# A change to a kernel

A Trainium2 kernel in raw Bass. Each change is traced through the code before it is run; then its result is given, and at the end why.

## The inputs

From the reference program:

~~~python
D_MODEL = 1024
BATCH = 1
SEQ = 1024
DEPTH = 2
DEC_BATCH = 8
DEC_SEQ = 4
PAST_LEN = 256
PAGE_SIZE = 128
NSA_HEADS = 8
NSA_KV_HEADS = 2
HEAD_DIM = 64
NSA_WIDTH = NSA_HEADS * HEAD_DIM
NSA_HG = NSA_HEADS // NSA_KV_HEADS
CMP_BLOCK = 32
CMP_HIDDEN = 2 * HEAD_DIM
SEL_BLOCK = 64
TOP_N = 16
WINDOW = 512
Q_BLOCK = 128
FORCE_BONUS = 1.0e4
ROPE_THETA = 10000.0
SSD_HEADS = 16
SSD_HEAD_DIM = 64
SSD_INNER = SSD_HEADS * SSD_HEAD_DIM
SSD_GROUPS = 2
SSD_STATE = 128
SSD_CONV = 4
SSD_CONV_CH = SSD_INNER + 2 * SSD_GROUPS * SSD_STATE
SSD_CHUNK = 64
GLA_HEADS = 4
GLA_DK = 128
GLA_DV = 256
GLA_KEY_WIDTH = GLA_HEADS * GLA_DK
GLA_VAL_WIDTH = GLA_HEADS * GLA_DV
GLA_GATE_RANK = 16
GLA_TAU = 16.0
GLA_CHUNK = 32
N_EVEN = (DEPTH + 1) // 2
N_ODD = DEPTH // 2
EVEN_SPLIT = [NSA_WIDTH, 3 * NSA_HEADS, 6 * NSA_KV_HEADS * HEAD_DIM, NSA_WIDTH,
              SSD_INNER, SSD_CONV_CH, SSD_HEADS]
EVEN_IN = sum(EVEN_SPLIT)
MIX_EVEN = NSA_WIDTH + SSD_INNER
F32 = jnp.float32
~~~

The reference program's inputs, by name, type and shape:

~~~text
x_prompt: float32 [1, 1024, 1024]
x_sample: float32 [8, 4, 1024]
c_prompt: float32 [1, 1024]
c_sample: float32 [8, 1024]
cache_nsa: float32 [1, 20, 128, 4, 2, 64]
cache_nsa_win: float32 [1, 8, 256, 2, 2, 64]
state_ssd_conv: float32 [1, 8, 3, 1536]
state_ssd: float32 [1, 8, 16, 64, 128]
state_gla: float32 [1, 8, 4, 128, 256]
page_table: int32 [8, 2]
norm_w: float32 [2, 1024]
w_mod: float32 [2, 1024, 3072]
b_mod: float32 [2, 3072]
w_in_even: float32 [1, 1024, 4392]
w_out_even: float32 [1, 1536, 1024]
nsa_cmp_pe: float32 [1, 2, 32, 64]
nsa_cmp_w1: float32 [1, 2, 2048, 128]
nsa_cmp_w2: float32 [1, 2, 128, 64]
ssd_conv_w: float32 [1, 4, 1536]
ssd_conv_b: float32 [1, 1536]
ssd_dt_bias: float32 [1, 16]
ssd_a_log: float32 [1, 16]
ssd_d: float32 [1, 16]
ssd_norm_w: float32 [1, 1024]
w_in_odd: float32 [1, 1024, 3088]
gla_w_gate2: float32 [1, 16, 512]
gla_b_gate: float32 [1, 512]
gla_norm_w: float32 [1, 256]
w_out_odd: float32 [1, 1024, 1024]
final_norm_w: float32 [1024]
~~~

## The kernel

This version passes the check below. Parts that the changes do not touch are left out, as marked.

~~~python
from contextlib import ExitStack
import numpy as np
import concourse.bass as bass
from concourse import mybir
F32 = mybir.dt.float32
BF16 = mybir.dt.bfloat16
I32 = mybir.dt.int32
ALU = mybir.AluOpType
ACT = mybir.ActivationFunctionType
AX = mybir.AxisListType
P = 128
D = 1024
KD = D // P
TP = 1024
# ... lines 15 to 17 left out
NTP = TP // P
NT = NTP + 1
PAST = 256
# ... lines 21 to 23 left out
H, G, HD = 8, 2, 64
HG = H // G
CB = 32
NCP = TP // CB
NCS = PAST // CB
# ... lines 29 to 33 left out
LH, LK, LV = 4, 128, 256
# ... lines 35 to 37 left out
SCALE = HD ** -0.5
# ... lines 39 to 44 left out
NKEY = TP + DB * PAST
# ... lines 46 to 54 left out
B_COLS = {"ident": (0, 128), "causal": (128, 256), "old": (256, 384), "cmp": (384, 384 + 8 * NCP),
          "new": (384 + 8 * NCP, 384 + 8 * NCP + 64), "later": (704, 832), "laterb": (832, 864)}
B_WIDTH = 864
def shape_constants():
# ... lines 59 to 68 left out
    same = t32[:, None] // DS == t32[None, :] // DS
# ... lines 70 to 75 left out
    g = (p // (HG * DS)) % G
    put(f, F_COLS, "own", g[:, None] == np.arange(G)[None, :])
# ... lines 78 to 82 left out
    ce = (np.arange(NCP) + 1) * CB - 1
    put(b, B_COLS, "cmp", np.where(ce[None, None, :] <= q, 0, NEG).reshape(P, NTP * NCP))
    rb, rt = p // (H * DS), p % DS
# ... lines 86 to 90 left out
    half = HD // 2
    inv = np.float32(10000.0) ** (-np.arange(half, dtype=np.float32) / np.float32(half))
# ... lines 93 to 103 left out
def new_sem(nc, name):
    BLOCK_SEMS.append(nc.alloc_semaphore(name))
    return BLOCK_SEMS[-1]
# ... lines 107 to 114 left out
def mm(nc, out, lhsT, rhs, start, stop):
    return nc.tensor.matmul(out, lhsT, rhs, start=start, stop=stop, skip_group_check=True)
def make_link(eng, sem, count):
    def link(ins):
        count[0] += 1
        ins.then_inc(sem, 1)
        eng.wait_ge(sem, count[0])
# ... lines 122 to 132 left out
def mod_products(nc, e, buf, b):
    for half in range(2):
        for k in range(KD):
            last = mm(nc, e.ps[0:9, b + half, :], e.cT[:, k, :], buf[:, k, half * 512:(half + 1) * 512], k == 0, k == KD - 1)
    return last
def mod_turn(nc, e, mrow, b, at):
    for f in range(KD):
        last = nc.tensor.transpose(e.ps[:, b, at + 9 * f:at + 9 * (f + 1)], mrow[:, f * P:(f + 1) * P], e.ident[0:9, 0:9])
    return last
def mod_finish(nc, e, link, l, kind, b, at):
    s = VEC["b_mod"][0] + 24 * l + 8 * kind
    out = e.mod[:, l, 8 * kind:8 * kind + 8, :]
    link(nc.vector.tensor_tensor(out, e.ps[:, b, at:at + 72].rearrange("p (f c) -> p f c", c=9), e.vec[:, s:s + 8][:, :, None].broadcast_to([P, 8, 9]), ALU.add))
# ... lines 146 to 151 left out
def block_load(nc, e, xT, hT):
    with ExitStack() as ctx:
# ... lines 154 to 161 left out
        masks_ready = new_sem(nc, "masks_ready")
        consts_in, c_in, vec_in = new_sem(nc, "consts_in"), new_sem(nc, "c_in"), new_sem(nc, "vec_in")
        x_in = [new_sem(nc, f"x_in{i}") for i in range(3)]
        wmod_in = [new_sem(nc, f"w_mod_in{i}") for i in range(2)]
        xt_done, xt_copied = new_sem(nc, "x_transposed"), new_sem(nc, "x_T_copied")
        cv_done, c_ready = new_sem(nc, "c_vec_transposed"), new_sem(nc, "c_T_ready")
        mod_done, mod_rows, mod_turned = new_sem(nc, "mod_done"), new_sem(nc, "mod_rows_ready"), new_sem(nc, "mod_turned")
        mod_taken = new_sem(nc, "mod_taken")
        xT_saved = new_sem(nc, "x_T_saved")
        NG = NT * 2
        with nc.Block() as block:
# ... lines 173 to 205 left out
            def _(pe):
# ... lines 207 to 214 left out
                for g in range(NG):
                    m, half = g // 2, g % 2
                    r = rows(m)
                    if half == 0:
# ... lines 219 to 221 left out
                    for j in range(4):
                        k = 4 * half + j
# ... lines 224 to 248 left out
            def _(dve):
# ... lines 250 to 260 left out
                for i in range(2):
                    dve.wait_ge(mod_turned, i + 1)
                    mod_finish(nc, e, link, 0, i, 4, 0)
                    dve.sem_inc(mod_taken, 1)
# ... lines 265 to 267 left out
def block_norm(nc, e, xT, hT, l, name, scratch, save=False):
    with ExitStack() as ctx:
# ... lines 270 to 272 left out
        squared, summed, root, rooted = (new_sem(nc, f"{name}_{s}") for s in ("squared", "summed", "root_in", "rooted"))
        normed, ones_set = new_sem(nc, f"{name}_normed"), new_sem(nc, f"{name}_ones_set")
        saved = new_sem(nc, f"{name}_x_saved")
# ... lines 276 to 324 left out
def block_attn_proj(nc, e, hT, A):
    cols = ATTN_COLS
    with ExitStack() as ctx:
        def sb(name, shape, dt=F32):
            return ctx.enter_context(nc.sbuf_tensor(name, shape, dt))
        w, w_in = e.w_attn, e.w_attn_in
        qrot8 = sb("q_rotated_samples", [P, 512])
        rope = sb("rope_table", [P, 2, NT, HD])
        t1, t2 = sb("rope_t1", [P, 2, 512]), sb("rope_t2", [P, 2, 512])
        per = sb("pe_rows", [2 * CB, 2, HD])
        rope_in = new_sem(nc, "rope_in")
        proj_done, q_freed, kv_freed = (new_sem(nc, s) for s in ("attn_proj_done", "q_bank_freed", "kv_bank_freed"))
        rot_mult, rot_done = new_sem(nc, "rope_mult"), new_sem(nc, "rope_done")
        tr_done, tr_act, tr_dve = (new_sem(nc, s) for s in ("attn_transposed", "attn_T_copied_act", "attn_T_copied_dve"))
        rows_out, pe_ready = e.stored["kv_rows"], new_sem(nc, "pe_T_ready")
# ... lines 340 to 346 left out
        with nc.Block() as block:
# ... lines 348 to 370 left out
            def _(pe):
# ... lines 372 to 381 left out
                def turn(i, source):
# ... lines 383 to 387 left out
                    for j in range(4):
                        s = source(m, r, j)
                        b, at = (4 + i % 2, j) if i < NT or j < 2 else (6 + i % 2, j - 2)
                        last = nc.tensor.transpose(e.ps[:, b, at * P:at * P + r], s, e.ident[0:r, 0:r])
# ... lines 392 to 404 left out
            def _(act):
# ... lines 406 to 410 left out
                for m in range(NT):
                    act.wait_ge(tr_done, m + 1)
                    r = rows(m)
                    nc.scalar.copy(A.QT[:, :, m * P:m * P + r], e.ps[:, 4 + m % 2, :].rearrange("p (j t) -> p j t", j=4)[:, :, 0:r]).then_inc(tr_act, 1)
# ... lines 415 to 418 left out
                for m in range(NT):
                    i, r = NT + m, rows(m)
                    act.wait_ge(tr_done, i + 1)
                    at = m * P if m < NTP else NKEY
                    nc.scalar.copy(A.KT[:, :, at:at + r], e.ps[:, 6 + i % 2, 0:256].rearrange("p (j t) -> p j t", j=2)[:, :, 0:r]).then_inc(tr_act, 1)
            @block.vector
            def _(dve):
                n = [0]
                def rotate(src, m, heads):
# ... lines 428 to 431 left out
                    shape = [r, a, b, HD]
                    v1 = t1[0:r, i % 2, 0:a * b * HD].rearrange("p (a b d) -> p a b d", a=a, b=b)
                    v2 = t2[0:r, i % 2, 0:a * b * HD].rearrange("p (a b d) -> p a b d", a=a, b=b)
# ... lines 435 to 446 left out
                for m in range(NT):
                    dve.wait_ge(proj_done, m + 1)
                    rotate(e.ps[0:rows(m), m % 4, :].rearrange("p (g a d) -> p g a d", g=G, a=HG), m, (G, HG))
                    dve.wait_ge(rot_mult, m + 1)
                    dve.sem_inc(q_freed, 1)
# ... lines 452 to 466 left out
            def _(pool):
                for i in range(3 * NT):
                    m, r = i % NT, rows(i % NT)
                    pool.wait_ge(rot_mult, i + 1)
                    if i < NT:
                        out = qrot(m)[0:r, :].rearrange("p (a g d) -> p g a d", a=HG, g=G)
                        a, b = G, HG
# ... lines 474 to 479 left out
                    v1 = t1[0:r, i % 2, 0:a * b * HD].rearrange("p (a b d) -> p a b d", a=a, b=b)
                    v2 = t2[0:r, i % 2, 0:a * b * HD].rearrange("p (a b d) -> p a b d", a=a, b=b)
                    nc.gpsimd.tensor_tensor(out, v1, v2, ALU.add).then_inc(rot_done, 1)
    end_block(nc)
def block_past(nc, e, A):
    NP = DB * NPG
    with ExitStack() as ctx:
        def sb(name, shape, dt=F32):
            return ctx.enter_context(nc.sbuf_tensor(name, shape, dt))
        page = sb("page_rows", [P, 4, 768])
        w1, w2 = sb("cmp_w1", [P, 2, CB // 2, 2 * HD]), sb("cmp_w2", [P, 2, HD])
        hid = sb("cmp_hidden", [P, 2, G, NKEY // CB])
        pt = sb("page_numbers", [1, NP], I32)
        pt_in, w2_in = new_sem(nc, "page_table_in"), new_sem(nc, "cmp_w2_in")
        w1_in, w1_used = [new_sem(nc, f"cmp_w1_in{i}") for i in range(2)], new_sem(nc, "cmp_w1_used")
        page_in = [new_sem(nc, f"page_in{i}") for i in range(4)]
        vpast_in = new_sem(nc, "v_past_in")
        tr_done, tr_act, tr_dve = (new_sem(nc, s) for s in ("page_transposed", "page_T_copied_act", "page_T_copied_dve"))
        hid_ready, cmp_done, zeroed = (new_sem(nc, s) for s in ("cmp_hidden_ready", "cmp_done", "v_cmp_zeroed"))
        with nc.Block() as block:
            @block.sync
            def _(sp):
                def load_w1(n):
                    w1v = e.nsa_cmp_w1[0, n // 2].rearrange("(c d) h -> d c h", d=HD)[:, (n % 2) * CB // 2:(n % 2 + 1) * CB // 2, :]
                    for g in range(G):
                        sp.dma_start(w1[g * HD:(g + 1) * HD, n % 2], w1v).then_inc(w1_in[n % 2], 16)
# ... lines 506 to 526 left out
            def _(pe):
                for i in range(NP):
# ... lines 529 to 532 left out
                    for j in range(4):
                        s = (0, 128, 256, 512)[j]
                        at = j % 2 * P
                        last = nc.tensor.transpose(e.ps[:, i % 2 + 2 * (j // 2), at:at + P], page[:, i % 4, s:s + P], e.ident)
# ... lines 537 to 539 left out
                for v in range(2):
                    for c in range(CB):
# ... lines 542 to 544 left out
                        for g in range(G):
                            last = mm(nc, e.ps[:, 2 + 2 * v + g, 0:NKEY // CB], w1[g * HD:(g + 1) * HD, n % 2, c % 16, :],
                                      A.cmpT[g * HD:(g + 1) * HD, v, c:NKEY:CB], c == 0, c == CB - 1)
# ... lines 548 to 551 left out
                for g in range(G):
                    mm(nc, e.ps[g * HD:(g + 1) * HD, 6, 0:NKEY // CB], w2[:, 0, :], hid[:, 0, g, :], True, True)
                for g in range(G):
                    for h in range(HG):
                        mm(nc, e.ps[h * 32:(h + 1) * 32, 7, g * HD:(g + 1) * HD], hid[:, 1, g, 0:NCP], w2[:, 1, :], True, True)
                for b in range(DB):
                    for g in range(G):
                        at = (b % 4) * P + g * HD
                        last = mm(nc, e.ps[0:NCS, b // 4, at:at + HD], hid[:, 1, g, NCP + b * NCS:NCP + (b + 1) * NCS], w2[:, 1, :], True, True)
                last.then_inc(cmp_done, 1)
            @block.scalar
            def _(act):
                for i in range(NP):
                    act.wait_ge(tr_done, i + 1)
                    nc.scalar.copy(A.KT[:, :, TP + i * P:TP + (i + 1) * P], e.ps[:, 2 + i % 2, 0:256].rearrange("p (j t) -> p j t", j=2)).then_inc(tr_act, 1)
# ... lines 567 to 573 left out
            def _(dve):
# ... lines 575 to 582 left out
                nc.vector.tensor_copy(A.kccT[:, :], e.ps[:, 6, 0:NKEY // CB])
                for h in range(HG):
                    nc.vector.tensor_copy(A.vcd[h * 32:(h + 1) * 32, :, h * HD:(h + 1) * HD],
                                          e.ps[h * 32:(h + 1) * 32, 7, 0:128].rearrange("p (g d) -> p g d", g=G))
# ... lines 587 to 589 left out
def block_attn_samples(nc, e, A):
    NK = PAST + TS
    with ExitStack() as ctx:
        def sb(name, shape, dt=F32):
            return ctx.enter_context(nc.sbuf_tensor(name, shape, dt))
        QS = sb("q_block_diagonal", [P, DB, G, HG * DS])
# ... lines 596 to 598 left out
        grow, coef = sb("gate_rows", [P, 2, 3]), sb("coef_samples", [P, 2, 3, G])
        acc = sb("acc_samples", [P, 2, HD])
        zeroed, q_ready, s_done, neg_ready, p_ready = (new_sem(nc, "smp_" + s) for s in ("q_zeroed", "q_ready", "scores", "neg_max", "p_ready"))
        pt_done, pt_ready, o_done, acc_done, g_in, o_out = (new_sem(nc, "smp_" + s) for s in ("p_turned", "p_T_ready", "o_done", "acc", "gates_in", "o_saved"))
        with nc.Block() as block:
            @block.sync
            def _(sp):
# ... lines 606 to 610 left out
                for f in range(2):
                    sp.wait_ge(acc_done, f + 1)
                    for b in range(4):
                        dst = e.o_save.rearrange("(b t) (h d) -> b h t d", t=DS, d=HD)[4 * f + b]
# ... lines 615 to 622 left out
            def _(pe):
                pe.wait_ge(q_ready, 1)
                for f in range(2):
                    lrows = QS[:, 4 * f:4 * f + 4, :, :].rearrange("p b g r -> p (b g r)")
                    for br in range(2):
                        for b in range(4):
                            at = TP + (4 * f + b) * PAST
                            mm(nc, e.ps[32 * b:32 * (b + 1), 4 * f + br, 0:PAST], lrows[:, 32 * b:32 * (b + 1)], A.KT[:, br, at:at + PAST], True, True)
                        mm(nc, e.ps[:, 4 * f + br, PAST:NK], lrows, A.KT[:, br, NKEY:NKEY + TS], True, False)
                        last = mm(nc, e.ps[:, 4 * f + br, PAST:NK], e.identb, e.B["new"][:, f * TS:(f + 1) * TS], False, True)
                    for b in range(4):
                        at = NCP + (4 * f + b) * NCS
                        last = mm(nc, e.ps[32 * b:32 * (b + 1), 4 * f, NK:NK + NCS], lrows[:, 32 * b:32 * (b + 1)], A.kccT[:, at:at + NCS], True, True)
                    last.then_inc(s_done, 1)
# ... lines 637 to 639 left out
                        for j, (s, n) in enumerate(((0, P), (P, P), (PAST, TS))):
                            nc.tensor.transpose(e.ps[0:n, 4 * f + 2 + br, j * P:(j + 1) * P], p[:, f, br, s:s + n], e.ident)
                    nc.tensor.transpose(e.ps[0:NCS, 4 * f + 2, 384:512], pc[:, f, :], e.ident).then_inc(pt_done, 1)
                for f in range(2):
                    pe.wait_ge(pt_ready, f + 1)
                    for b in range(4):
                        mm(nc, e.ps[32 * b:32 * (b + 1), 4 * f + 1, 0:P], pcT[:, f, 32 * b:32 * (b + 1)], A.vcs[:, 4 * f + b, :], True, True)
                    for br in range(2):
                        out = e.ps[:, 4 * f + 1, (br + 1) * P:(br + 2) * P]
                        mm(nc, out, pT[0:TS, f, br, PAST:384], A.kvrow[0:TS, NTP, (384, 640)[br]:(512, 768)[br]], True, False)
                        for b in range(4):
                            for n in range(NPG):
                                last = mm(nc, out[32 * b:32 * (b + 1)], pT[:, f, br, n * P + 32 * b:n * P + 32 * (b + 1)],
                                          A.vpast[:, (4 * f + b) * NPG + n, br * P:(br + 1) * P], False, n == NPG - 1)
                    last.then_inc(o_done, 1)
            @block.scalar
            def _(act):
                for f in range(2):
                    act.wait_ge(neg_ready, f + 1)
                    for br in range(2):
                        nc.scalar.activation(p[:, f, br, :], e.ps[:, 4 * f + br, 0:NK], ACT.Exp, bias=neg[:, f, br + 1:br + 2], scale=SCALE,
                                             accum_out=den[:, f, br + 1:br + 2])
                    nc.scalar.activation(pc[:, f, :], e.ps[:, 4 * f, NK:NK + NCS], ACT.Exp, bias=neg[:, f, 0:1], scale=SCALE,
                                         accum_out=den[:, f, 0:1]).then_inc(p_ready, 1)
            @block.vector
            def _(dve):
                link = make_link(dve, e.dve_step, e.dve_n)
                dve.wait_ge(zeroed, 1)
                for g in range(G):
                    last = nc.vector.tensor_copy(QS[g * HD:(g + 1) * HD, :, g, :].rearrange("p b (h t) -> p b h t", t=DS),
                                                 A.QT[g * HD:(g + 1) * HD, :, TP:T].rearrange("p h (b t) -> p b h t", t=DS))
                last.then_inc(q_ready, 1)
                for f in range(2):
                    dve.wait_ge(s_done, f + 1)
                    nc.vector.tensor_reduce(mx[:, f, 0:1], e.ps[:, 4 * f, NK:NK + NCS], AX.X, ALU.max)
                    nc.vector.tensor_reduce(mx[:, f, 1:2], e.ps[:, 4 * f, 0:NK], AX.X, ALU.max)
                    link(nc.vector.tensor_reduce(mx[:, f, 2:3], e.ps[:, 4 * f + 1, 0:NK], AX.X, ALU.max))
                    nc.vector.tensor_scalar(neg[:, f, :], mx[:, f, :], -SCALE, None, ALU.mult).then_inc(neg_ready, 1)
                for f in range(2):
                    dve.wait_ge(pt_done, f + 1)
                    for br in range(2):
                        nc.vector.tensor_copy(pT[:, f, br, 0:PAST], e.ps[:, 4 * f + 2 + br, 0:PAST])
                        nc.vector.tensor_copy(pT[0:TS, f, br, PAST:384], e.ps[0:TS, 4 * f + 2 + br, PAST:384])
                    nc.vector.tensor_copy(pcT[:, f, :], e.ps[0:NCS, 4 * f + 2, 384:512]).then_inc(pt_ready, 1)
                dve.wait_ge(g_in, 16 * 24)
                link(nc.vector.reciprocal(den[:, :, :], den[:, :, :]))
                link(nc.vector.tensor_tensor(den[:, :, :], den[:, :, :], grow[:, :, :], ALU.mult))
                for f in range(2):
                    for g in range(G):
                        last = nc.vector.tensor_scalar(coef[:, f, :, g], den[:, f, :], e.F["own"][:, g:g + 1], None, ALU.mult)
                link(last)
                for f in range(2):
                    dve.wait_ge(o_done, f + 1)
                    for i in range(3 * G):
                        br, g = i // G, i % G
                        o = e.ps[:, 4 * f + 1, br * P + g * HD:br * P + (g + 1) * HD]
                        if i == 0:
                            last = nc.vector.tensor_scalar(acc[:, f, :], o, coef[:, f, br, g:g + 1], None, ALU.mult)
                        else:
                            last = nc.vector.scalar_tensor_tensor(acc[:, f, :], o, coef[:, f, br, g:g + 1], acc[:, f, :], ALU.mult, ALU.add)
                        if i < 3 * G - 1:
                            link(last)
                    last.then_inc(acc_done, 1)
    end_block(nc)
def attention_items():
    items = []
    for i in range(NT):
        items.append(("z", i, 0, 0))
        if i < NTP:
            items.append(("cmp", i, 0, 0))
        if i:
            items.append(("fin", i - 1, 0, 0))
        if i < NTP:
            items += [("att", i, h, br) for h in range(H) for br in range(2)]
    items.append(("fin", NT - 1, 0, 0))
    return items
def block_attn_prompt(nc, e, A):
    items = attention_items()
    with ExitStack() as ctx:
        def sb(name, shape, dt=F32):
# ... lines 720 to 731 stand in the diff
            blocks = {"z": 0, "cmp": 2, "fin": 4, "att": i + 1 - lo}[kind]
            plan.append((s, a, g, v, lo, blocks))
            s += kind != "fin"
            a += kind in ("cmp", "att")
            g += -(-blocks // 4)
            v += kind in ("cmp", "att")
        groups = lambda n: [(plan[n][2] + x, 4 * x, min(4, plan[n][5] - 4 * x)) for x in range(-(-plan[n][5] // 4))]
        def wait_turned_copied(eng, g):
            eng.wait_ge((pt_dve, pt_act)[g % 2], g // 2 + 1)
        def wait_scores_taken(eng, s):
            eng.wait_ge(p_ready, s + 1)
        def copy_group(eng, copy, n, parity, sem):
            kind, i, h, br = items[n]
            for g, b0, nb in groups(n):
                if g % 2 != parity:
                    continue
                eng.wait_ge(t_done, g + 1)
                if kind == "fin":
                    r = rows(i)
                    src = e.ps[:, 4 + g % 2, :].rearrange("p (j t) -> p j t", j=4)[:, :, 0:r]
                    copy(A.oT[:, :, i * P:i * P + r], src).then_inc(sem, 1)
                else:
                    copy(pT[:, g % 4, 0:nb * P], e.ps[:, 4 + g % 2, 0:nb * P]).then_inc(sem, 1)
        with nc.Block() as block:
            @block.sync
            def _(sp):
                sp.dma_start(w[:, :, :], e.w_in_even[0, :, E_ZA:E_ZB].rearrange("(k p) n -> p k n", p=P)).then_inc(w_in, 16)
            @block.tensor
            def _(pe):
                def scores(n):
                    kind, i, h, br = items[n]
                    s, _, _, _, lo, blocks = plan[n]
                    if kind == "fin":
                        return
                    if s >= 2:
                        wait_scores_taken(pe, s - 2)
                    r, two = rows(i), 2 * (s % 2)
                    if kind == "z":
                        if i == 0:
                            pe.wait_ge(w_in, 16)
# ... lines 772 to 791 stand in the diff
                    last.then_inc(s_done, 1)
                def turn(n):
                    kind, i, h, br = items[n]
                    s = plan[n][0]
                    if kind == "z":
                        return
                    if kind == "fin":
                        pe.wait_ge(acc_ready, i + 1)
                    else:
                        wait_scores_taken(pe, s)
                    r = rows(i)
                    for g, b0, nb in groups(n):
                        if g >= 2:
                            wait_turned_copied(pe, g - 2)
                        for j in range(nb):
                            src = acc[0:r, i % 2, j * P:(j + 1) * P] if kind == "fin" else p[:, s % 2, (b0 + j) * P:(b0 + j + 1) * P]
                            last = nc.tensor.transpose(e.ps[:, 4 + g % 2, j * P:j * P + r], src, e.ident[0:r, 0:r])
                        last.then_inc(t_done, 1)
                def values(n):
                    kind, i, h, br = items[n]
                    _, _, _, v, lo, blocks = plan[n]
                    if kind in ("z", "fin"):
                        return
                    if kind == "cmp" and i:
                        pe.wait_ge(o_scaled, i)
                    if kind == "att" and h == 0 and br == 0:
                        pe.wait_ge(cmp_taken, i + 1)
                    for g, b0, nb in groups(n):
                        wait_turned_copied(pe, g)
                        for j in range(nb):
                            pt = pT[:, g % 4, j * P:(j + 1) * P]
                            if kind == "cmp":
                                last = mm(nc, e.ps[:, 6, j * 256:(j + 1) * 256], pt, A.vcd[:, j, :], True, True)
                            else:
                                at = (384, 640)[br] + (h // HG) * HD
                                last = mm(nc, e.ps[:, 6 + br, h * HD:(h + 1) * HD], pt, A.kvrow[:, lo + b0 + j, at:at + HD],
                                          b0 + j == 0, b0 + j == blocks - 1)
                    last.then_inc(pv_done, 1)
                scores(0)
                scores(1)
                for n in range(len(items)):
                    turn(n)
                    if n + 2 < len(items):
                        scores(n + 2)
                    values(n)
            @block.scalar
            def _(act):
                def exps(n):
                    kind, i, h, br = items[n]
                    s, a, _, _, _, blocks = plan[n]
                    if kind == "fin":
                        return
                    two, r = 2 * (s % 2), rows(i)
                    if kind == "z":
                        act.wait_ge(s_done, s + 1)
                        if i >= 2:
                            act.wait_ge(acc_ready, i - 1)
                        nc.scalar.activation(zs[0:r, i % 2, :], e.ps[0:r, two, :], ACT.Silu).then_inc(p_ready, 1)
                        return
                    act.wait_ge(neg_ready, a + 1)
                    if kind == "cmp":
                        nc.scalar.activation(p[:, s % 2, 0:H * NCP], p[:, s % 2, 0:H * NCP], ACT.Exp, scale=SCALE).then_inc(p_ready, 1)
                    else:
                        src = e.ps[:, two:two + 2, :].rearrange("p b n -> p (b n)")[:, 0:blocks * P]
                        nc.scalar.activation(p[:, s % 2, 0:blocks * P], src, ACT.Exp, bias=neg[:, a % 4:a % 4 + 1], scale=SCALE,
                                             accum_out=den[:, i % 2, br + 1, h:h + 1]).then_inc(p_ready, 1)
                for n in range(len(items) + 1):
                    if n < len(items):
                        exps(n)
                    if n:
                        copy_group(act, nc.scalar.copy, n - 1, 1, pt_act)
# ... lines 863 to 873 stand in the diff
                    else:
                        pool.wait_ge(p_ready, plan[[x[:2] for x in items].index(("z", i))][0] + 1)
                        pool.wait_ge(t_done, plan[items.index(("fin", i - 2, 0, 0))][2] + 1)
                        nc.gpsimd.tensor_tensor(o, A.o_smp[:, :], zs[0:r, i % 2, :], ALU.mult).then_inc(acc_ready, 1)
            @block.vector
            def _(dve):
                link = make_link(dve, e.dve_step, e.dve_n)
                def maxima(n):
                    kind, i, h, br = items[n]
                    s, a, _, _, _, blocks = plan[n]
                    if kind in ("z", "fin"):
                        return
                    two = 2 * (s % 2)
                    dve.wait_ge(s_done, s + 1)
                    if kind == "cmp":
                        sc = e.ps[:, two:two + 2, 0:HG * NCP].rearrange("p g (h n) -> p g h n", h=HG)
                        top = mx[:, a % 4, :].rearrange("p (g h) -> p g h", g=G)
                        link(nc.vector.tensor_reduce(top, sc, AX.X, ALU.max))
                        nc.vector.tensor_tensor(p[:, s % 2, 0:H * NCP].rearrange("p (g h n) -> p g h n", g=G, h=HG), sc,
                                                top[:, :, :, None].broadcast_to([P, G, HG, NCP]), ALU.subtract).then_inc(neg_ready, 1)
                    else:
                        src = e.ps[:, two:two + 2, :].rearrange("p b n -> p (b n)")[:, 0:blocks * P]
                        link(nc.vector.tensor_reduce(mx[:, a % 4, 0:1], src, AX.X, ALU.max))
                        nc.vector.tensor_scalar(neg[:, a % 4:a % 4 + 1], mx[:, a % 4, 0:1], -SCALE, None, ALU.mult).then_inc(neg_ready, 1)
                def cmp_sums(n):
                    _, i, _, _ = items[n]
                    s, _, _, v, _, _ = plan[n]
                    gates = A.gates[:, i, 0:H]
                    c = coef[:, i % 2, 0, :]
                    dve.wait_ge(p_ready, s + 1)
                    link(nc.vector.tensor_reduce(c, p[:, s % 2, 0:H * NCP].rearrange("p (h n) -> p h n", h=H), AX.X, ALU.add))
                    link(nc.vector.reciprocal(c, c))
                    link(nc.vector.tensor_tensor(c, c, gates, ALU.mult))
                    if i == 0:
                        link(nc.vector.tensor_scalar(c, c, e.F["valid"], None, ALU.mult))
                    dve.wait_ge(pv_done, v + 1)
                    if i >= 2:
                        dve.wait_ge(t_done, plan[items.index(("fin", i - 2, 0, 0))][2] + 1)
                    nc.vector.tensor_tensor(acc[:, i % 2, :].rearrange("p (h d) -> p h d", h=H), e.ps[:, 6, :].rearrange("p (h d) -> p h d", h=H),
                                            c[:, :, None].broadcast_to([P, H, HD]), ALU.mult).then_inc(cmp_taken, 1)
                def tile_sums(n):
                    _, i, _, _ = items[n]
                    s, _, _, v, _, _ = plan[n]
                    c = coef[:, i % 2, 1:3, :]
                    link(nc.vector.reciprocal(c, den[:, i % 2, 1:3, :]))
                    link(nc.vector.tensor_tensor(c, c, A.gates[:, i, H:3 * H].rearrange("p (a h) -> p a h", a=2), ALU.mult))
                    dve.wait_ge(pv_done, v + 1)
                    if i >= 2:
                        dve.wait_ge(acc_ready, i - 1)
                    for br in range(2):
                        last = nc.vector.tensor_tensor(tmp[:, i % 2, br, :].rearrange("p (h d) -> p h d", h=H), e.ps[:, 6 + br, :].rearrange("p (h d) -> p h d", h=H),
                                                       c[:, br, :][:, :, None].broadcast_to([P, H, HD]), ALU.mult)
                    last.then_inc(o_scaled, 1)
                for n in range(len(items) + 1):
                    if n < len(items):
                        maxima(n)
                    if n:
                        copy_group(dve, nc.vector.tensor_copy, n - 1, 0, pt_dve)
                        if items[n - 1][0] == "cmp":
                            cmp_sums(n - 1)
                        if items[n - 1][0] == "att" and items[n - 1][2:] == (H - 1, 1):
                            tile_sums(n - 1)
    end_block(nc)
def block_ssd_proj(nc, e, hT, S):
    NG = KC * 3
    with ExitStack() as ctx:
        def sb(name, shape, dt=F32):
            return ctx.enter_context(nc.sbuf_tensor(name, shape, dt))
        w, wdt = sb("w_xbc", [P, 2, KD, 256]), sb("w_dt", [P, KD, SH])
        raw, raws, acc = sb("xbc_raw", [P, 2, 3 + TP]), sb("xbc_raw_samples", [P, 2, DB, 3 + DS]), sb("conv_acc", [P, 2, T])
        prow, prevT = sb("conv_state_rows", [DB * 3, CCH]), sb("conv_state_T", [P, KC, DB * 3])
        cv, cvrow = sb("conv_last", [P, KC, 27]), sb("conv_last_rows", [27, CCH])
        x1, x2, x3 = (sb(f"softplus_{i}", [P, NT, SH]) for i in range(3))
        w_in, dt_in, prev_in = [new_sem(nc, f"w_xbc_in{i}") for i in range(2)], new_sem(nc, "w_dt_in"), new_sem(nc, "conv_state_in")
        names = ("zeroed", "prev_done", "prev_ready", "proj_done", "raw_ready", "prev_put", "conv_done", "act_done", "kept", "cv_turned", "cv_copied", "dt_done", "abs_ready", "dt_act")
        zeroed, prev_done, prev_ready, proj_done, raw_ready, prev_put, conv_done, act_done, kept, cv_turned, cv_copied, dt_done, abs_ready, dt_act = \
            (new_sem(nc, "conv_" + s) for s in names)
        out = e.stored["conv"]
        with nc.Block() as block:
            @block.sync
# ... lines 954 to 1073 left out
def block_ssd_scan(nc, e, hT, S):
# ... lines 1075 to 1077 left out
    with ExitStack() as ctx:
        def sb(name, shape, dt=F32):
            return ctx.enter_context(nc.sbuf_tensor(name, shape, dt))
# ... lines 1081 to 1088 left out
        w_in, out = new_sem(nc, "w_z_b_in"), e.stored["ssd_state"]
        done = {u: new_sem(nc, f"scan_{u}_done") for u in UNITS}
        taken = {(u, t): new_sem(nc, f"scan_{u}_taken_{t}") for u in UNITS for t in TAKERS[u]}
        names = ("small_ready", "decays_ready", "L_ready", "W_ready", "xdt_ready", "xdt2_ready", "hdec_ready", "y_summed", "y_gated", "y_squared", "var_ready", "std_ready", "yn_ready", "h_ready")
        small, decays, L_ready, W_ready, xdt_ready, xdt2_ready, hdec_ready, y_summed, y_gated, y_squared, var_ready, std_ready, yn_ready, h_ready = \
            (new_sem(nc, "scan_" + s) for s in names)
        order = [(u, i if u != "yT" else i - 1) for i in range(NTP) for u in UNITS if not (u == "yT" and i == 0)] + [("yT", NTP - 1), ("out", 0)]
        pair = {ui: 2 * (n % 4) for n, ui in enumerate(order)}
        before = {ui: order[n - 4] for n, ui in enumerate(order) if n >= 4}
        with nc.Block() as block:
# ... lines 1099 to 1107 left out
            def _(pe):
# ... lines 1109 to 1114 left out
                for u, i in order:
                    b = unit(u, i)
                    tok = slice(i * P, (i + 1) * P)
                    if u == "cb":
                        for g in range(G):
# ... lines 1120 to 1122 left out
                        for g in range(G):
# ... lines 1124 to 1139 left out
                    elif u == "inter":
                        pe.wait_ge(h_ready, i + 1)
                        for g in range(G):
# ... lines 1143 to 1150 left out
                    elif u == "upd":
                        pe.wait_ge(xdt2_ready, i + 1)
                        pe.wait_ge(taken["cb", "act"], i + 1)
                        for g in range(G):
# ... lines 1155 to 1201 left out
            def _(pool):
                link = make_link(pool, e.pool_step, e.pool_n)
                nc.gpsimd.memset(h[:, :], 0.0).then_inc(h_ready, 1)
                for i in range(NTP):
# ... lines 1206 to 1211 left out
                    pool.sem_inc(xdt_ready, 1)
# ... lines 1213 to 1225 left out
            def _(dve):
# ... lines 1227 to 1236 left out
                for i in range(NTP):
# ... lines 1238 to 1268 left out
                    dve.sem_inc(h_ready, 1)
# ... lines 1270 to 1272 left out
def block_ssd_samples(nc, e, hT, S):
    R = TS
    tok = slice(TP, T)
    with ExitStack() as ctx:
        def sb(name, shape, dt=F32):
            return ctx.enter_context(nc.sbuf_tensor(name, shape, dt))
        w = sb("w_z_b_samples", [P, 2, KD, 512])
        cc, sm, bt = sb("cb_cum_s", [R, 96]), sb("decays_s", [R, 2, SH]), sb("b_rows_s", [R, G, P])
        CTm, Bm = sb("c_T_masked", [P, G, DB, R]), sb("b_rows_masked", [R, G, DB, P])
# ... lines 1282 to 1285 left out
        sem = lambda s: new_sem(nc, "ssds_" + s)
# ... lines 1287 to 1291 left out
        with nc.Block() as block:
# ... lines 1293 to 1302 left out
            def _(pool):
                link = make_link(pool, e.pool_step, e.pool_n)
                nc.gpsimd.tensor_copy(tmp[:, :].rearrange("p (h q) -> p h q", h=SH), S.dta[0:R, NTP, :][:, :, None].broadcast_to([R, SH, SP_])).then_inc(dta_wide, 1)
                for g in range(G):
# ... lines 1307 to 1309 left out
                for g in range(G):
# ... lines 1311 to 1330 left out
            def _(pe):
                for g in range(G):
# ... lines 1333 to 1355 left out
                for b in range(DB):
# ... lines 1357 to 1370 left out
                    for g in range(G):
# ... lines 1372 to 1412 left out
            def _(dve):
# ... lines 1414 to 1416 left out
                nc.vector.tensor_copy(bt[:, :, :], e.ps[0:R, 6, 96:352].rearrange("p (g n) -> p g n", g=G)).then_inc(bank6_free, 1)
# ... lines 1418 to 1420 left out
                dve.sem_inc(exps_in, 1)
                dve.sem_inc(bank6_free, 1)
                link(nc.vector.tensor_tensor(L[:, :].rearrange("p (h t) -> p h t", h=SH), e.ps[0:R, 7, :].rearrange("p (h t) -> p h t", h=SH),
                                             cc[:, 64:80][:, :, None].broadcast_to([R, SH, R]), ALU.subtract))
                dve.sem_inc(bank7_free, 1)
                dve.sem_inc(L_ready, 1)
                dve.wait_ge(L_ready, 2)
                for g in range(G):
# ... lines 1429 to 1450 left out
def block_out(nc, e, name, W, mix, l, xT, load_x, mods=()):
    K, NB = len(mix), 6 if mods else 8
    with ExitStack() as ctx:
# ... lines 1454 to 1456 left out
        sem = lambda s: new_sem(nc, f"{name}_{s}")
# ... lines 1458 to 1461 left out
        with nc.Block() as block:
# ... lines 1463 to 1500 left out
            def _(dve):
                link = make_link(dve, e.dve_step, e.dve_n)
                def finish(i):
                    dve.wait_ge(mod_turned, i + 1)
                    mod_finish(nc, e, link, mods[i][0], mods[i][1], 6, 0)
                    dve.sem_inc(mod_taken, 1)
# ... lines 1507 to 1525 left out
def layer_even(nc, e, hT):
    e.g_save = nc.dram_tensor("gates_save", [TS, 3 * H], F32, kind="Internal").ap()
    e.o_save = nc.dram_tensor("o_save", [TS, H * HD], F32, kind="Internal").ap()
# ... lines 1529 to 1533 left out
    with nc.sbuf_tensor("o_T", [P, 4, T], F32) as oT:
        A = Env()
        A.hT, A.oT = hT, oT
        with ExitStack() as ctx:
            def sb(name, shape, dt=F32):
                return ctx.enter_context(nc.sbuf_tensor(name, shape, dt))
            A.kvrow, A.QT = sb("kv_rows", [P, NT, 768]), sb("q_T", [P, HG, T])
            A.KT, A.gates = sb("k_T", [P, 2, NKEY + TS]), sb("gates", [P, NT, 3 * H])
            A.peT, A.kccT = sb("pe_T", [P, 2 * CB]), sb("k_cmp_T", [P, NKEY // CB])
            A.o_smp = sb("o_samples", [TS, H * HD])
            A.vcd, A.vcs = sb("v_cmp_diag", [P, G, HG * HD]), sb("v_cmp_samples", [NCS, DB, P])
# ... lines 1545 to 1553 left out
        S = Env()
        with ExitStack() as ctx:
            def sb(name, shape, dt=F32):
                return ctx.enter_context(nc.sbuf_tensor(name, shape, dt))
# ... lines 1558 to 1565 left out
def block_gla_proj(nc, e, h2, Q):
    NQ = 8 * 3
    with ExitStack() as ctx:
        def sb(name, shape, dt=F32):
            return ctx.enter_context(nc.sbuf_tensor(name, shape, dt))
# ... lines 1571 to 1573 left out
        A, E = sb("gate_sums", [P, LH, T]), sb("gate_tmp", [P, 2, T])
        w_in, g_in = [new_sem(nc, f"w_qkv_in{i}") for i in range(2)], new_sem(nc, "w_glr_in")
        sem = lambda s: new_sem(nc, "gla_" + s)
# ... lines 1577 to 1707 left out
def block_gla_scan(nc, e, h2, Q):
    with ExitStack() as ctx:
        def sb(name, shape, dt=F32):
            return ctx.enter_context(nc.sbuf_tensor(name, shape, dt))
        att = sb("att", [P, 2, LH, P])
        kr = sb("k_hat_rows", [P, 2, P // LC, LH, P])
        S = sb("gla_state", [P, 2, LH, LV])
        rs, og, junk, ss = sb("silu_r", [P, 2, LH * LV]), sb("o_gated", [P, 2, LH * LV]), sb("o_square", [P, LV]), sb("o_norm", [P, 2, LH])
        sem = lambda s: new_sem(nc, "glas_" + s)
        zeroed, att_done, att_ready, kr_ready, r_done, r_taken, intra_done, upd_done, s_ready, inter_done, sq_done, var_ready, std_ready, o_taken, o_gated, yT_done, yT_taken = \
            (sem(s) for s in ("zeroed", "att", "att_ready", "kr_ready", "r", "r_taken", "intra", "upd", "state_ready", "inter", "squared", "var", "std", "o_taken", "o_gated", "yT", "yT_taken"))
# ... lines 1719 to 1721 left out
        with nc.Block() as block:
# ... lines 1723 to 1728 left out
            def _(pe):
# ... lines 1730 to 1738 left out
                for i in range(NTP):
                    tok = slice(i * P, (i + 1) * P)
# ... lines 1741 to 1760 left out
                    for h in range(LH):
                        mm(nc, e.ps[:, 4 + h // 2, (h % 2) * LV:(h % 2 + 1) * LV], att[:, i % 2, h, :], Q.V[:, i, h * LV:(h + 1) * LV], h % 2 == 0, False)
                    for j in range(NC):
                        n = i * NC + j
                        row = slice(j * LC, (j + 1) * LC)
# ... lines 1766 to 1778 left out
            def _(act):
                act.wait_ge(zeroed, 4)
                for i in range(NTP):
# ... lines 1782 to 1784 left out
                    for j in range(NC):
                        row = slice(j * LC, (j + 1) * LC)
# ... lines 1787 to 1800 left out
            def _(pool):
                nc.gpsimd.memset(att[:, :, :, :], 0.0).then_inc(zeroed, 1)
# ... lines 1803 to 1809 left out
            def _(dve):
# ... lines 1811 to 1820 left out
                for i in range(NTP):
                    dve.wait_ge(att_done, i + 1)
                    nc.vector.copy_predicated(att[:, i % 2, :, :], mask, e.ps[:, 0, :].rearrange("p (h t) -> p h t", h=LH)).then_inc(att_ready, 1)
# ... lines 1824 to 1845 left out
def block_gla_samples(nc, e, h2, Q):
    R = TS
    tok = slice(TP, T)
    with ExitStack() as ctx:
        def sb(name, shape, dt=F32):
            return ctx.enter_context(nc.sbuf_tensor(name, shape, dt))
        att, kr = sb("att_s", [R, LH, R]), sb("k_hat_rows_s", [R, LH, P])
        qm, km = sb("q_masked", [P, LH, DB, R]), sb("k_hat_masked", [R, DB, LH, P])
        S, N = sb("gla_state_in", [P, 2, LH, LV]), sb("gla_state_new", [P, 2, LH, LV])
        rs, og, junk, ss = sb("silu_r_s", [R, LH * LV]), sb("o_gated_s", [R, LH * LV]), sb("o_square_s", [R, LV]), sb("o_norm_s", [R, LH])
        sem = lambda s: new_sem(nc, "glab_" + s)
        zeroed, att_done, att_ready, kr_ready, km_ready, qm_ready, r_done, r_taken = (sem(s) for s in ("zeroed", "att", "att_ready", "kr_ready", "km", "qm", "r", "r_taken"))
# ... lines 1858 to 1860 left out
        with nc.Block() as block:
# ... lines 1862 to 1869 left out
            def _(pe):
# ... lines 1871 to 1880 left out
                for h in range(LH):
                    mm(nc, e.ps[0:R, 4 + h // 2, (h % 2) * LV:(h % 2 + 1) * LV], att[:, h, :], Q.V[0:R, NTP, h * LV:(h + 1) * LV], h % 2 == 0, False)
# ... lines 1883 to 1917 left out
            def _(pool):
                nc.gpsimd.memset(att[:, :, :], 0.0).then_inc(zeroed, 1)
# ... lines 1920 to 1932 left out
            def _(dve):
# ... lines 1934 to 1936 left out
                nc.vector.copy_predicated(att[:, :, :], mask, e.ps[0:R, 0, 0:LH * R].rearrange("p (h t) -> p h t", h=LH)).then_inc(att_ready, 1)
# ... lines 1938 to 1956 left out
def block_store(nc, e, yT):
    NG = NT * 2
    with ExitStack() as ctx:
        y = ctx.enter_context(nc.sbuf_tensor("y_out", [P, 4, D], F32))
        turned, ya, yd, out = new_sem(nc, "y_turned"), new_sem(nc, "y_copied_act"), new_sem(nc, "y_copied_dve"), [e.stored[f"y{i}"] for i in range(4)]
        with nc.Block() as block:
            @block.tensor
            def _(pe):
                for g in range(NG):
                    m, half = g // 2, g % 2
# ... lines 1967 to 1969 left out
                    for j in range(4):
                        last = nc.tensor.transpose(e.ps[0:r, g % 8, j * P:(j + 1) * P], yT[:, 4 * half + j, m * P:m * P + r], e.ident)
                    last.then_inc(turned, 1)
            def copies(eng, copy, half, sem_):
                for m in range(NT):
                    g, r = 2 * m + half, rows(m)
# ... lines 1976 to 1978 left out
                    copy(y[0:r, m % 4, 512 * half:512 * (half + 1)], e.ps[0:r, g % 8, :]).then_inc(sem_, 1)
# ... lines 1980 to 2018 left out
def build(nc, a, outs):
# ... lines 2020 to 2031 left out
    with ExitStack() as ctx:
        def sb(name, shape, dt=F32):
            return ctx.enter_context(nc.sbuf_tensor(name, shape, dt))
        e.ps = ctx.enter_context(nc.psum_tensor("banks", [P, 8, 512], F32))
# ... lines 2036 to 2038 left out
        e.F = {k: e.kf[:, s:t] for k, (s, t) in F_COLS.items()}
        e.B = {k: e.kb[:, s:t] for k, (s, t) in B_COLS.items()}
# ... lines 2041 to 2046 left out
        e.pool_step, e.pool_n = nc.alloc_semaphore("pool_step"), [0]
# ... lines 2048 to 2057 left out
_OUTS = [(1, TP, D), (DB, DS, D), (1, 1, TP, 4, G, HD), (1, DB, DS, 4, G, HD), (1, 1, WIN, 2, G, HD),
         (1, DB, PAST, 2, G, HD), (1, 1, 3, CCH), (1, DB, 3, CCH), (1, 1, SH, SP_, SN), (1, DB, SH, SP_, SN),
         (1, 1, LH, LK, LV), (1, DB, LH, LK, LV)]
def kernel(**inputs):
# ... lines 2062 to 2066 left out
    for name, v in {**given, **shape_constants()}.items():
# ... lines 2068 to 2074 left out
~~~

## The check

Each version is built for the chip and then run in the instruction-level simulator with its race detector on. The run must end, and the outputs must be finite and agree with the reference within bounds. A version can fail by a data race, a semaphore race, a deadlock, NaN or inf, wrong values, a read of memory that it has not written, or a refusal by the build. The simulator fills memory that was never written with NaN and refuses most reads of bytes that still belong to an earlier tile. The race detector takes semaphore waits and drains, with what follows from them, as order. Queue order serves between TensorE's matmuls and transposes, except in the row-tile case below; on another engine it does not order a compute instruction's write after an earlier compute instruction's read, whatever the distance. It also counts as data races, when nothing orders them, two engines on one PSUM bank and 32-partition quadrant, reads included; two matmuls from different row tiles of one tiling mode into one bank and quadrant; and two Pool instructions in which different Q7 cores both read or both write the same 16 partitions, the cores being counted from each operand's start partition. A wait on an engine's compute instruction covers its earlier compute instructions. Most reads of SBUF or PSUM bytes last written under another tensor's name are refused, padding included.

## Change 1, to the kernel above

~~~diff
--- before.py
+++ after.py
@@ -720,12 +720,14 @@
             return ctx.enter_context(nc.sbuf_tensor(name, shape, dt))
         w = sb("w_z_a", [P, KD, 512])
         p, pT = sb("p_att", [P, 2, 1024]), sb("p_T_att", [P, 4, 512])
+        qz = sb("q_T_zeroed", [P, 2, G, HG * P])
         zs, acc, tmp = sb("silu_z_a", [P, 2, 512]), sb("acc_att", [P, 2, 512]), sb("tmp_att", [P, 2, 2, 512])
         mx, neg = sb("row_max_att", [P, 4, 8]), sb("neg_max_att", [P, 4])
         den, coef = sb("den_att", [P, 2, 3, H]), sb("coef_att", [P, 2, 3, H])
         names = ("w_in", "scores", "neg_ready", "p_ready", "turned", "pT_ready_dve", "pT_ready_act", "pv_done", "cmp_taken", "o_scaled", "acc_ready", "fin_copied")
         w_in, s_done, neg_ready, p_ready, t_done, pt_dve, pt_act, pv_done, cmp_taken, o_scaled, acc_ready, cmp_scaled = \
             (new_sem(nc, "att_" + s) for s in names)
+        qz_zeroed, q_ready = new_sem(nc, "att_q_zeroed"), new_sem(nc, "att_q_ready")
         plan, s, a, g, v, c = [], 0, 0, 0, 0, 0
         for kind, i, h, br in items:
             lo = max(0, i - WIN // P) if br else 0
@@ -772,20 +774,21 @@
                         for k in range(KD):
                             last = mm(nc, e.ps[0:r, two, :], A.hT[:, k, i * P:i * P + r], w[:, k, :], k == 0, k == KD - 1)
                     elif kind == "cmp":
+                        pe.wait_ge(q_ready, i + 1)
                         for h in range(H):
                             g = h // HG
-                            mm(nc, e.ps[:, two + g, (h % HG) * NCP:(h % HG + 1) * NCP], A.QT[g * HD:(g + 1) * HD, h % HG, i * P:(i + 1) * P],
-                               A.kccT[g * HD:(g + 1) * HD, 0:NCP], h % HG == 0, False)
+                            mm(nc, e.ps[:, two + g, (h % HG) * NCP:(h % HG + 1) * NCP], qz[:, i % 2, g, (h % HG) * P:(h % HG + 1) * P],
+                               A.kccT[:, 0:NCP], h % HG == 0, False)
                         mask = e.B["cmp"][:, i * NCP:(i + 1) * NCP][:, None, :].broadcast_to([P, HG, NCP])
                         for g in range(G):
                             last = mm(nc, e.ps[:, two + g, 0:HG * NCP].rearrange("p (h n) -> p h n", h=HG), e.identb, mask, False, True)
                     else:
                         g = h // HG
-                        q = A.QT[g * HD:(g + 1) * HD, h % HG, i * P:(i + 1) * P]
+                        q = qz[:, i % 2, g, (h % HG) * P:(h % HG + 1) * P]
                         for c in range(-(-blocks // 4)):
                             nb = min(4, blocks - 4 * c)
                             at = (lo + 4 * c) * P
-                            mm(nc, e.ps[:, two + c, 0:nb * P], q, A.KT[g * HD:(g + 1) * HD, br, at:at + nb * P], True, False)
+                            mm(nc, e.ps[:, two + c, 0:nb * P], q, A.KT[:, br, at:at + nb * P], True, False)
                             if c == 0 and br and i >= WIN // P:
                                 mm(nc, e.ps[:, two, 0:P], e.identb, e.B["old"], False, False)
                         last = mm(nc, e.ps[:, two + c, (nb - 1) * P:nb * P], e.identb, e.B["causal"], False, True)
@@ -863,11 +866,23 @@
             @block.gpsimd
             def _(pool):
                 link = make_link(pool, e.pool_step, e.pool_n)
+                def queries(i):
+                    for g in range(G):
+                        half = slice(g * HD, (g + 1) * HD)
+                        link(nc.gpsimd.tensor_copy(qz[half, i % 2, g, :].rearrange("p (h t) -> p h t", h=HG), A.QT[half, :, i * P:(i + 1) * P]))
+                    pool.sem_inc(q_ready, 1)
+                nc.gpsimd.memset(qz[:, :, :, :], 0.0).then_inc(qz_zeroed, 1)
+                pool.wait_ge(qz_zeroed, 1)
+                queries(0)
+                queries(1)
                 for i in range(NT):
                     r = rows(i)
                     o = acc[0:r, i % 2, :]
                     if i < NTP:
                         pool.wait_ge(o_scaled, i + 1)
+                        if i + 2 < NTP:
+                            pool.wait_ge(s_done, plan[items.index(("att", i, H - 1, 1))][0] + 1)
+                            queries(i + 2)
                         link(nc.gpsimd.tensor_tensor(o, o, tmp[:, i % 2, 0, :], ALU.add))
                         link(nc.gpsimd.tensor_tensor(o, o, tmp[:, i % 2, 1, :], ALU.add))
                         nc.gpsimd.tensor_tensor(o, o, zs[0:r, i % 2, :], ALU.mult).then_inc(acc_ready, 1)
~~~

### Trace

1. Hunks in order.
 - Allocations: `qz` `[P, 2, G, HG * P]` F32 is added, with semaphores `qz_zeroed` and `q_ready`.
 - `scores`, cmp: adds `pe.wait_ge(q_ready, i + 1)`. lhsT becomes `qz[:, i % 2, g, ...]` and rhs becomes `A.kccT[:, 0:NCP]`, still into banks `two + g`.
 - `scores`, att: q comes from `qz`, rhs is `A.KT[:, br, ...]` on all partitions, into banks `two + c`.
 - Pool: `queries(i)`, a memset, two initial calls, and `queries(i + 2)` behind an `s_done` wait in the loop.

2. Shapes and mathematics. `qz[half, i % 2, g, :]` viewed as (h t) is [64, 4, 128], and `A.QT[half, :, i * P:(i + 1) * P]` is also [64, 4, 128]. Slot g holds queries only on partitions 64g to 64g+63, and the memset gives zero on the other 64. The PE slice `(h % HG) * P` selects block h%4, the same vector that the old code took from QT. A contraction over 128 adds 64 products of zero with K values of the other group.

3. Could those extra K values be NaN? In `block_attn_proj`, Act writes `A.KT[:, :, at:at + r]` on all partitions for both j. `A.kccT[:, :]` is copied whole from bank 6, and both halves of bank 6 are filled by `e.ps[g * HD:(g + 1) * HD, 6, ...]`. Columns read are those read before, at most 1024. The old code read both halves for its two groups. All are finite, and zero times finite is zero. QT columns 0 to 1023 are written for m = 0..7 on all partitions under its own name.

4. Operand legality. lhsT is [128,128] and rhs is [128, up to 512], both in SBUF from partition 0. Output is at most 512 fp32, one bank. Pool copies are SBUF to SBUF, starting at partition 0 or 64, and touch no PSUM. The memset covers 2*2*512 elements per partition, so both slots and both groups are initialised before any copy.

5. PSUM groups. In cmp, h = 0 starts bank two and h = 4 starts bank two+1; the mask matmuls follow without start. For att, each bank c gets its start on the first matmul. Flags are unchanged. The 64-row tiles are gone from these scores, so the products and mask matmuls now share full row height; no new row-tile pairing arises. Who may still be reading the banks is guarded by the kept `wait_scores_taken(pe, s - 2)`.

6. Pool ordering at start. `memset(...).then_inc(qz_zeroed, 1)` is followed by `pool.wait_ge(qz_zeroed, 1)`. That matters, because the g=1 copy starts at partition 64: its core 0 writes partitions 64–79, which core 4 wrote in the memset. The wait orders the pair. Each copy then passes through `link`, which waits for its own increment. Consecutive copies g=0, g=1, g=0, g=1 are therefore ordered. The Trainium skill's GPSIMD page says consecutive Pool instructions are no barrier between cores, and the completion waits provide the order here.

7. Pool ordering inside the loop. At i = 1 the unlinked instruction in front is the mult of i = 0 with `then_inc(acc_ready, 1)`, using cores 0–7 on partitions 0–127. The g=0 copy next uses cores 0–3 on 0–63, the same core map. Its link wait covers the earlier mult too. Only then is the g=1 copy issued, with cores 0–3 on 64–127. Could it meet the mult's core 4? No, the link has ordered that. The following `tensor_tensor(o, o, tmp...)` comes after the g=1 link. For i = 6 and 7 no copies are issued and the sequence is the old one.

8. `q_ready` values. `pool.sem_inc(q_ready, 1)` follows the second link wait, so both copies have completed although the increment is a sequencer one. Initially it reaches 2; loop trip i = 0 makes 3 (tile 2), i = 3 makes 6 (tile 5), and i = 5 makes 8 (tile 7). The cmp of tile i waits for i+1: 1, 2, 3, ..., 8. Only Pool increments it, one at a time. The att scores of tile i follow its cmp on the PE queue, so that wait covers them.

9. Overwriting a slot. `queries(i + 2)` writes slot i%2, last read by the scores of tile i. The wait is `s_done >= plan[("att", i, 7, 1)][0] + 1`. Items z, cmp and att each add one to s and increment `s_done` once; fin returns and adds nothing. For i = 0 the list is z0, cmp0, 16 att, so att(0,7,1) has s = 17 and the wait is 18. For i = 1, z1 = 18, cmp1 = 19, atts 20 to 35, wait 36. For i = 5, the base is 90, so the last att is 107 and the wait is 108. All matmuls on tile i's slot have completed, because matmuls complete in order. Tile i+1 reads the other slot.

10. Does a cycle form? PE issues `scores(n + 2)` before `values(n)`. cmp(2) scores are issued at n = att(1,7,1). They need q_ready 3, so Pool trip 0, so `o_scaled` 1 and `s_done` 18. `o_scaled` 1 comes from `tile_sums` after values of att(0,7,1), which PE issues one tile earlier. For cmp(1), q_ready 2 is already initial, so PE can pass cmp(1) scores at n = att(0,7,1) and run the values that free trip 0. In the middle, cmp(5) needs trip 3, whose values lie before tile 4's atts on PE. For cmp(7), trip 5 likewise. fin(i) waits `acc_ready` i+1, behind `queries(i + 2)`, whose `s_done` increment was issued before fin(i). No cycle appears.

11. Other Pool consumers. `acc_ready` comes later by two copies; `tile_sums`, the zs writes and turns all wait on counts, so the delay changes no order. The i = 8 branch has its own waits and is untouched.

12. Space. `qz` takes 2*2*512*4 = 8192 B. The block's own tensors become 16384 + 8192*3 + 4096*2 + 8192 + 528 = 57872 B. `block_past` already fits with page 12288, w1 16384, w2 512, hid 1536 and pt 64 = 30784, plus cmpT, which needs at least 24576 for columns to NKEY, and vpast 16384: 71744 B beside the same base. With cmpT and vpast released, the prompt block stays below that peak; with vpast alone kept it would be 74256, 2512 above. The allocation lines and constants are left out, so the exact total cannot be formed; nothing printed shows an overflow.

13. Semaphores. Two more are allocated in a block that had 12; the scan block allocates more at once. `pool_step` gains 16 increments through the shared counter, consistent with its waits.

14. Weighing. Every new access has a writer and an ordering wait. The riskiest is Pool overwriting slot i%2 in `queries(i + 2)`, closed by the `s_done` wait on att(i,7,1), and next the g=1 copy's shifted core map, closed by `link`. The remaining doubt is the space total that cannot be formed. The version is expected to pass.

Verdict before the run: it passes the check (chance of passing: 90 in 100).

### Result

The version passed the check.

## Why change 1 passed

A near version failed with a data race:

~~~text
RaceCondition: Serialization hazard (Pool instruction with Q7 core 0 reading SBUF partitions 64-79 then Pool instruction with Q7 core 4 reading SBUF partitions 64-79): the earlier instruction is Pool instruction #53 and engine Pool is only synchronized with Pool instructions through #51 when the current instruction issues; two Q7 cores both reading, or both writing, the same 16 SBUF partitions at the same time can corrupt data and hang the Pool engine (seen on trn2 hardware). Make the Pool engine wait for the earlier instruction's completion before it issues the current one.
Earlier instruction:
[cut]
~~~

From that version to this one:

~~~diff
--- before.py
+++ after.py
@@ -870,6 +870,6 @@
                     for g in range(G):
                         half = slice(g * HD, (g + 1) * HD)
-                        last = nc.gpsimd.tensor_copy(qz[half, i % 2, g, :].rearrange("p (h t) -> p h t", h=HG), A.QT[half, :, i * P:(i + 1) * P])
-                    last.then_inc(q_ready, 1)
+                        link(nc.gpsimd.tensor_copy(qz[half, i % 2, g, :].rearrange("p (h t) -> p h t", h=HG), A.QT[half, :, i * P:(i + 1) * P]))
+                    pool.sem_inc(q_ready, 1)
                 nc.gpsimd.memset(qz[:, :, :, :], 0.0).then_inc(qz_zeroed, 1)
                 pool.wait_ge(qz_zeroed, 1)
~~~

The easiest break is on the Pool queue. In `queries(i)` the g = 1 copy starts at partition 64, so its core 0 serves partitions 64-79. The adds that follow, `nc.gpsimd.tensor_tensor(o, o, tmp[:, i % 2, 0, :], ALU.add)`, start at partition 0, so there core 4 serves those partitions.

The near version issued both copies without `link` and ended with `last.then_inc(q_ready, 1)`. That signals PE but makes Pool wait for nothing. Its message reports core 0 and then core 4 reading partitions 64-79, with Pool synchronized only through #51 while the earlier instruction is #53. The message does not name the pair. It is likely the g = 1 copy inside the loop and the first add after it: the g = 0 copy reads only partitions 0-63, and the memset reads nothing.

Here each copy goes through `link`, whose `eng.wait_ge(sem, count[0])` holds Pool until that copy completes. The rule comes from the message and the check: in two Pool instructions, different Q7 cores may not both read, or both write, the same 16 partitions without a wait or an explicit drain between them. The Trainium skill's GPSIMD page agrees that consecutive Pool instructions are no barrier.

Slot reuse is held by the `s_done` wait on att(i, 7, 1), and PE's first read by `pe.wait_ge(q_ready, i + 1)`.

On a chip. No chip run of this version is shown, and a pass in the simulator leaves that open.

The trace in hindsight. The forecast was right. Steps 6 and 7 decided it: the g = 1 copy has a shifted core map, and the following `tensor_tensor(o, o, tmp...)` comes only after the g = 1 link, which is the wait the near version lacked. The recount agrees: `s_done` waits of 18, 36 and 108, `q_ready` reaching 8, 16 added `pool_step` increments, and 57872, 71744 and 74256 bytes. Step 12 rested on left-out lines for the lifetimes of `cmpT` and `vpast`. The pass settles the space doubt, since the build accepted `qz`, and it agrees with step 10, which found no cycle.

To carry over. When Pool instructions starting at different partitions are added among existing ones, list the core that serves each 16-partition group in every pair, neighbouring or not, and where different cores both read or both write one group, check that Pool itself waits for completion between them. An increment meant for another engine is not such a wait.
